# A change to a kernel

A Trainium2 kernel in raw Bass. Each change is traced through the code before it is run; then its result is given, and at the end why.

## The inputs

From the reference program:

~~~python
D_MODEL = 1024
BATCH = 1
SEQ = 256
DEPTH = 2
DEC_BATCH = 8
DEC_SEQ = 1
PAST_LEN = 2048
PAGE_SIZE = 128
SSD_HEADS = 16
SSD_HEAD_DIM = 64
SSD_INNER = SSD_HEADS * SSD_HEAD_DIM
SSD_GROUPS = 2
SSD_STATE = 128
SSD_CONV_DIM = SSD_INNER + 2 * SSD_GROUPS * SSD_STATE
CONV_WIDTH = 4
CHUNK = 128
LRU_HEADS = 16
LRU_BLOCK = 64
LRU_WIDTH = LRU_HEADS * LRU_BLOCK
LRU_C = 8.0
MIX_WIDTH = SSD_INNER + LRU_WIDTH
IN_WIDTH = SSD_INNER + SSD_CONV_DIM + SSD_HEADS + 2 * LRU_WIDTH
D_FF = 2816
N_EXPERTS = 8
TOP_K = 2
D_FF_EXPERT = 3584
N_DENSE = (DEPTH + 1) // 2
N_MOE = DEPTH // 2
EPS = 1e-6
kernel_name = "hymba_ssd_rglru_moe_step"
~~~

The reference program's inputs, by name, type and shape:

~~~text
x_prompt: float32 [1, 256, 1024]
x_sample: float32 [8, 1, 1024]
state_ssd: float32 [2, 8, 16, 64, 128]
state_ssd_conv: float32 [2, 8, 3, 1536]
state_lru: float32 [2, 8, 1024]
state_lru_conv: float32 [2, 8, 3, 1024]
ln_mix: float32 [2, 1024]
w_in: float32 [2, 1024, 4624]
ssd_conv_w: float32 [2, 4, 1536]
ssd_conv_b: float32 [2, 1536]
ssd_dt_bias: float32 [2, 16]
ssd_A_log: float32 [2, 16]
ssd_D: float32 [2, 16]
ssd_norm: float32 [2, 1024]
lru_conv_w: float32 [2, 4, 1024]
lru_conv_b: float32 [2, 1024]
lru_w_a: float32 [2, 16, 64, 64]
lru_b_a: float32 [2, 1024]
lru_w_x: float32 [2, 16, 64, 64]
lru_b_x: float32 [2, 1024]
lru_lambda: float32 [2, 1024]
lru_norm: float32 [2, 1024]
w_out: float32 [2, 2048, 1024]
ln_ffn: float32 [2, 1024]
ffn_w_gate: float32 [1, 1024, 2816]
ffn_w_up: float32 [1, 1024, 2816]
ffn_w_down: float32 [1, 2816, 1024]
moe_w_router: float32 [1, 1024, 8]
moe_w_gate: float32 [1, 8, 1024, 3584]
moe_w_up: float32 [1, 8, 1024, 3584]
moe_w_down: float32 [1, 8, 3584, 1024]
ln_final: float32 [1024]
~~~

## The kernel

This version passes the check below. Parts that the changes do not touch are left out, as marked.

~~~python
from contextlib import ExitStack
import concourse.bass as bass
from concourse import mybir
P = 128
F32 = mybir.dt.float32
F32R = mybir.dt.float32r
I32 = mybir.dt.int32
ALU = mybir.AluOpType
ACT = mybir.ActivationFunctionType
AX = mybir.AxisListType
LAYERS = 2
D = 1024
KD = D // P
TP, NB = 256, 8
T = TP + NB
Q = 128
# ... lines 17 to 24 left out
NE, FE = 8, 3584
STEPS = FE // 512
EPS = 1e-6
LRU_C = 8.0
TINY = 1e-30
# ... lines 30 to 37 stand in the diff
JOBS = NE * PASSES
PA = dict(ln_mix=0, conv_w=8, conv_b=56, ssd_norm=68, lru_norm=76, ln_ffn=84, b_a=92, b_x=100, lam=108)
# ... lines 40 to 47 left out
    def add(self, bank, *name):
        assert name not in self.where, name
        self.where[name] = (bank, self.count[bank])
        self.count[bank] += 1
BA, BB, BN, Q0, Q1, Q2, Q3, Q4 = range(8)
# ... lines 53 to 67 left out
def plan_fills():
    pl = BankPlan()
# ... lines 70 to 73 left out
    samples = [0] * LAYERS
# ... lines 75 to 81 left out
    for l in range(LAYERS):
# ... lines 83 to 134 left out
        if l == 0:
            for m in range(0, FT, 2):
                for kind in ("fg", "fu"):
                    for i in range(2):
                        tile(kind, m + i)
            for m in range(KD):
                tile("fd", m)
# ... lines 142 to 148 stand in the diff
        pl.add(Q3 + i, "gather", i)
    return pl
PLAN = plan_fills()
def dense_units():
    units = []
    def proj(kind, w, l, col, m_tiles, k_parts, last):
# ... lines 155 to 159 left out
        for kind, col, n in (("xbc", COL_XBC, XBC), ("xl", COL_XL, XT), ("z", COL_Z, XT), ("gate", COL_GATE, XT)):
# ... lines 161 to 185 left out
STREAM = expert_stream()
PER_JOB = len(STREAM)
# ... lines 188 to 191 left out
def trunk(nc, a, o):
    with ExitStack() as ctx:
        def sb(name, shape, dt=F32):
            return ctx.enter_context(nc.sbuf_tensor(name, shape, dt))
        def sem(name):
            return ctx.enter_context(nc.semaphore(name))
        bank = [ctx.enter_context(nc.psum_tensor(f"bank{i}", [P, 512], F32)) for i in range(8)]
        ident = sb("ident", [P, P])
        ones = sb("ones", [P, P])
# ... lines 201 to 203 left out
        before = sb("before", [P, P])
        iota = sb("iota", [P, P])
        low_index = sb("low_index", [P, NE, NE])
        valid = sb("valid", [P, 3])
        sam_bc = sb("sam_bc", [P, 2, 4 * P])
        eps = sb("eps", [P, 1])
        w_router = sb("w_router", [P, KD, NE])
# ... lines 211 to 220 left out
        most = sb("most", [P, 2])
        dts = sb("dts", [HEADS, 6, T])
        DT, DTA, CUM, DEC, WDEC = 4, 5, 0, 1, 2
# ... lines 224 to 235 left out
        hn = mixer_ctx.enter_context(nc.sbuf_tensor("hn", [P, KD, T], F32))
        gate_w = mixer_ctx.enter_context(nc.sbuf_tensor("gate_w", [P, 2, XT, P], F32))
        xT = mixer_ctx.enter_context(nc.sbuf_tensor("xT", [P, KD, T], F32))
        at = [0]
        space = [arena]
        def carve(*shape):
            n = 1
            for s in shape:
                n *= s
            ap = space[0][:, at[0]:at[0] + n]
            at[0] += n
            names = "abcd"[:len(shape)]
            if len(shape) == 1:
                return ap
            return ap.rearrange(f"p ({' '.join(names)}) -> p {' '.join(names)}",
                                **{k: s for k, s in zip(names, shape)})
        raw_seg = at[0]
        raw = carve(XBC, T + 3)
        at[0] = raw_seg
# ... lines 255 to 258 left out
        at[0] = xlraw_at
        ig = carve(XT, T)
        at[0] = xlraw_at
        stf = carve(XT, NS)
        at[0] = xlraw_at + XT * (T + 3)
# ... lines 264 to 270 left out
        at[0] = ygl_at
# ... lines 272 to 276 left out
        at[0] = dtxe_at
# ... lines 278 to 280 left out
        at[0] = r_at
        crow = carve(XBC * P)
        at[0] = r_at + XT * T
        th_at = at[0]
        th = carve(XT, T)
        at[0] = th_at
        lrow = carve(XT * P)
        at[0] = th_at + XT * T
# ... lines 289 to 293 left out
        at[0] = 0
# ... lines 295 to 298 left out
        def ffn(name, *shape, dt=F32R):
            return ffn_ctx.enter_context(nc.sbuf_tensor(name, [P, *shape], dt))
# ... lines 301 to 311 left out
        hn_hi = ffn("hn_hi", KD, T)
        ffn("squares_place", th_at + XT * T - 4 * UNIT - 2 * FT * T - KD * T, dt=F32)
# ... lines 314 to 325 stand in the diff
        cmp_a = carve(3, NE, NE)
        cmp_b = carve(3, NE, NE)
        ex = carve(3, NE)
        picked = carve(3, NE)
        gates = carve(3, NE)
        position = carve(3, NE)
        slot_of = carve(JOBS + 1, 3)
# ... lines 333 to 351 stand in the diff
        zeroed = sem("zeroed")
        par_landed = sem("par_landed")
# ... lines 354 to 360 left out
        dve_step = sem("dve_step")
        act_step = sem("act_step")
        pool_step = sem("pool_step")
        sq_ready = sem("sq_ready")
        hn_ready = sem("hn_ready")
# ... lines 366 to 402 left out
        mix_lo_ready = sem("mix_lo_ready")
        lam_step = sem("lam_step")
# ... lines 405 to 411 stand in the diff
        hi_ready = sem("hi_ready")
        lo_ready = sem("lo_ready")
        at_hi_ready = sem("at_hi_ready")
        xg_hi_ready = sem("xg_hi_ready")
        acc_done = sem("acc_done")
# ... lines 417 to 420 left out
        selm_ready = sem("selm_ready")
        ysb_ready = sem("ysb_ready")
        y_ready = sem("y_ready")
        gfin_landed = sem("gfin_landed")
        y_out = sem("y_out")
# ... lines 426 to 443 left out
            return par[:, l, c0:c0 + 288].rearrange("p (b k m) -> p k m b", b=NB, k=3)[:, k]
        def lru_state_cols(l, k):
# ... lines 446 to 452 stand in the diff
            return (i - len(UNITS)) % RING
        landed0 = [sum(slot_of_unit(i) == s for i in range(len(UNITS))) for s in range(RING)]
        def unit_used(eng, j):
            if j in HALVES:
                eng.wait_ge(half_used, HALVES.index(j) + 1)
            else:
                b, n = fill(*UNITS[SPLIT[j]][5])
                eng.wait_ge(full[b], n + 1)
# ... lines 461 to 480 left out
        def load_parameters(eng, l):
            np_loads = 0
            def rows(view, tile, r0, n):
# ... lines 484 to 504 left out
        def _(sp):
            for i, (w, l, k0, kn, c, last, cols) in enumerate(UNITS):
                if i - RING in SPLIT:
                    sp.wait_ge(flo_ready, SPLIT.index(i - RING) + 1)
                elif i >= RING:
                    b, n = fill(*UNITS[i - RING][5])
                    sp.wait_ge(full[b], n + 1)
# ... lines 512 to 516 left out
            def load(slot, view, e, k0, kn, c, cn):
                dst = wring[:, slot, :].rearrange("p (k n) -> p k n", k=kn)
                src = view[bass.ds(e, 1), :, k0:k0 + kn, c:c + cn].rearrange("a p k n -> p (a k) n")
                sp.dma_start(dst, src).then_inc(w_landed[slot], 16)
            def job(e, j, first):
                for p, (mat, s, h) in enumerate(STREAM):
                    if first and p < RING:
                        sp.wait_ge(flo_ready, len(SPLIT) - RING + p + 1)
                    else:
                        sp.wait_ge(lo_ready, j * PER_JOB + p - RING + 1)
# ... lines 527 to 542 left out
        def _(pool):
# ... lines 544 to 547 left out
            nc.gpsimd.memset(ident[:, :], 0.0).then_inc(pool_step, 1)
            nc.gpsimd.memset(ones[:, :], 1.0).then_inc(pool_step, 1)
            nc.gpsimd.memset(low_index[:, :, :], 1.0).then_inc(pool_step, 1)
            nc.gpsimd.memset(valid[:, :], 1.0).then_inc(pool_step, 1)
            nc.gpsimd.memset(gate_w[:, :, :, :], 0.0).then_inc(zeroed, 1)
            pool.wait_ge(pool_step, 4)
            for dst, src, op, fill_with, base, pattern, mult in (
                    (ident[:, :], ident[:, :], ALU.not_equal, 1.0, 0, [[-1, P]], 1),
# ... lines 556 to 562 stand in the diff
            nc.gpsimd.memset(mean_g[:, :], 1.0 / 512).then_inc(consts_ready, 1)
            nc.gpsimd.memset(eps[:, :], EPS).then_inc(consts_ready, 1)
# ... lines 565 to 570 left out
            for l in range(LAYERS):
                if l:
                    b, n = fill("gx", l - 1, XT - 1)
                    pool.wait_ge(full[b], n + 1)
                    b, n = fill("dt", l - 1)
                    pool.wait_ge(full[b], n + 1)
                    b, n = fill("fd", KD - 1)
                    pool.wait_ge(full[b], n + 1)
# ... lines 579 to 591 left out
                for i in range(5):
                    b, n = fill("rows", l, i)
                    pool.wait_ge(evac[b], n + 1)
# ... lines 595 to 598 left out
                for i in range(2):
                    b, n = fill("final", l, i)
                    pool.wait_ge(evac[b], n + 1)
# ... lines 602 to 627 left out
                for i in range(2):
                    b, n = fill("hrows", l, i)
                    pool.wait_ge(evac[b], n + 1)
                pool.dma_start(lru_p[l], hrow[0:1, :]).then_inc(hrows_out, 16)
                pool.dma_start(lru_s[l], hrow[1:9, :]).then_inc(hrows_out, 16)
                for half, src in enumerate((ygl, ysz)):
                    for i in range(XT):
                        k = XT * (1 - half) + i
                        pool.wait_ge(mix_hi_ready, 16 * l + XT * half + i + 1)
                        nc.gpsimd.tensor_tensor(mix_lo[:, k], src[:, i, :], mix_hi[:, k].bitcast(F32), ALU.subtract
                                                ).then_inc(mix_lo_ready, 1)
            pool.wait_ge(hrows_out, LAYERS * 32)
            b, n = fill("logits")
# ... lines 641 to 652 stand in the diff
            pool.wait_ge(final_out, LAYERS * 16)
            pool.wait_ge(hrows_out, LAYERS * 32)
            for q in range(2):
                pool.wait_ge(st_stored[q], LAYERS * 64)
        @block.tensor
        def _(pe):
            def begin(*name):
                b, n = fill(*name)
                if n:
                    pe.wait_ge(evac[b], n)
                return bank[b]
            def done(ins, *name):
                ins.then_inc(full[fill(*name)[0]], 1)
            def evacuated(*name):
                b, n = fill(*name)
                pe.wait_ge(evac[b], n + 1)
            def mm(out, lhsT, rhs, start=True, stop=True):
                return nc.tensor.matmul(out, lhsT, rhs, start=start, stop=stop)
            def flip(out, in_):
                k = in_.shape[0]
                return nc.tensor.transpose(out, in_, ident[0:k, 0:k])
# ... lines 674 to 734 left out
            for l in range(LAYERS):
# ... lines 736 to 787 left out
                for i in range(5):
                    out = begin("rows", l, i)
                    src = raw if i < 3 else xlraw
# ... lines 791 to 891 left out
            out = begin("logits")
# ... lines 893 to 915 stand in the diff
            done(ins, "rank")
            def gather(bank_ready, filled):
                for i in range(2):
# ... lines 919 to 930 stand in the diff
            gather(lambda i: begin("gather", i), lambda ins, i: done(ins, "gather", i))
            def product(out, a_hi, a_lo, slot, cols, start, stop):
                for i, (x, w) in enumerate(((a_hi, w_hi), (a_lo, w_hi), (a_hi, w_lo))):
                    ins = mm(out, x, w[:, slot, cols], start=start and i == 0, stop=stop and i == 2)
                return ins
            def gate_or_up(b, j, p, n):
                pe.wait_ge(evac[b], moe0[b] + n)
                for h in range(2):
                    pe.wait_ge(lo_ready, j * PER_JOB + p + h + 1)
# ... lines 940 to 943 left out
                    ins.then_inc(split_used if h == 0 else full[b], 1)
            def transposes(s, n):
                pe.wait_ge(evac[U_BANK], moe0[U_BANK] + n + 1)
                pe.wait_ge(evac[T_BANK], moe0[T_BANK] + n)
                for i in range(4):
                    ins = flip(bank[T_BANK][:, i * P:(i + 1) * P], act_h[:, s % 2, i * P:(i + 1) * P])
                ins.then_inc(full[T_BANK], 1)
            def down(s, j, p, n):
                pe.wait_ge(evac[T_BANK], moe0[T_BANK] + n + 1)
                for k in range(4):
                    if k % 2 == 0:
                        pe.wait_ge(lo_ready, j * PER_JOB + p + k // 2 + 1)
                    c = slice(k * P, (k + 1) * P)
                    for h in range(2):
                        ins = product(bank[Y_BANKS[h]][:, :], at_hi[:, s % 2, c], at_lo[:, s % 2, c],
                                      (p + k // 2) % SPLITS, slice(1024 * (k % 2) + 512 * h, 1024 * (k % 2) + 512 * h + 512),
                                      s == 0 and k == 0, s == STEPS - 1 and k == 3)
# ... lines 961 to 975 stand in the diff
                    if s == 0:
                        for b in X_BANKS:
                            pe.wait_ge(evac[b], moe0[b] + j)
                    gate_or_up(G_BANK, j, STREAM.index(("g", s, 0)), n)
                    if s > 0:
# ... lines 981 to 990 stand in the diff
                    b = X_BANKS[i]
# ... lines 992 to 1005 stand in the diff
            jobs = nc.values_load(passes[0:1, 0:1], engines=[PE], min_val=NE, max_val=JOBS)
            with nc.If(jobs > NE):
                with pe.Fori(NE, JOBS) as j:
# ... lines 1009 to 1017 stand in the diff
                b, n = fill(*name)
                act.wait_ge(full[b], n + 1)
                return bank[b]
            def evacd(ins, *name):
                ins.then_inc(evac[fill(*name)[0]], 1)
            def evacuated(*name):
                b, n = fill(*name)
                act.wait_ge(evac[b], n + 1)
            def f(out, in_, fn=ACT.Copy, **kw):
                return nc.scalar.activation(out, in_, fn, **kw)
# ... lines 1028 to 1045 left out
            for m in range(KD):
                evacuated("x", m)
                f(sq[:, m], xT[:, m], ACT.Square).then_inc(sq_ready, 1)
            for l in range(LAYERS):
# ... lines 1050 to 1057 left out
                for m in range(XBC + 1):
                    if m < XBC:
                        evacd(f(raw[:, m, 3:], filled("xbc", l, m)[:, 0:T]), "xbc", l, m)
                    if m > 0:
                        act.wait_ge(conv_ready, 22 * l + m)
                        f(xc[:, m - 1, 0:TP], xc[:, m - 1, 0:TP], ACT.Silu).then_inc(xc_ready, 1)
                act.wait_ge(conv_ready, 22 * l + 13)
                f(xc[:, :, TP:T], xc[:, :, TP:T], ACT.Silu).then_inc(xc_ready, 1)
# ... lines 1066 to 1072 left out
                for c in range(NC):
                    f(dts[:, DEC, c * Q:(c + 1) * Q], dts[:, CUM, c * Q:(c + 1) * Q], ACT.Exp, scale=-1.0,
                      bias=dts[:, CUM, (c + 1) * Q - 1:(c + 1) * Q])
                f(sdt[:, 0:NB], dts[:, DTA, TP:T], ACT.Exp)
                f(dts[:, 3, 0:1], dts[:, CUM, TP - 1:TP], ACT.Exp).then_inc(dec_ready, 1)
# ... lines 1078 to 1118 left out
                for m in range(XT):
# ... lines 1120 to 1122 left out
                    if m == INTRA_AT:
                        act.wait_ge(mult_arg, l + 1)
                        f(th[:, :, :], th[:, :, :], ACT.Sqrt).then_inc(mult_ready, 1)
# ... lines 1126 to 1138 left out
                def squares(dst, src, ready, count, done_):
                    act.wait_ge(ready, count)
                    f(dst, src, ACT.Square).then_inc(done_, 1)
# ... lines 1142 to 1152 left out
                for q, j in enumerate(OUT[l]):
                    if q % 2:
                        for m in (q - 1, q):
                            evacuated("out", l, m)
                            f(sq[:, m], xT[:, m], ACT.Square).then_inc(sq_ready, 1)
# ... lines 1158 to 1161 left out
                if l == 0:
                    ffn_region_free(act)
                    for k in range(KD):
                        act.wait_ge(hn_ready, 8 + k + 1)
                        f(hn_hi[:, k], hn[:, k]).then_inc(hn_hi_ready, 1)
                    for i, j in enumerate(FFN):
# ... lines 1168 to 1180 left out
                        if w == "ffn_w_down" and i % 2:
                            m = last[1]
# ... lines 1183 to 1189 stand in the diff
                mat, s, h = STREAM[p]
                n = j * STEPS + s + 1
                if h == 0:
                    act.wait_ge(split_used, j * (PER_JOB // 2) + p // 2 + 1)
                elif mat == "d":
                    act.wait_ge(down_done, n)
                else:
                    b = G_BANK if mat == "g" else U_BANK
                    act.wait_ge(full[b], moe0[b] + n)
            def split(j, p, first=False):
                if not first:
                    used(j, p - SPLITS)
                slot = p % RING
                act.wait_ge(w_landed[slot], 16 * (landed0[slot] + j * (PER_JOB // RING) + p // RING + 1))
                f(w_hi[:, p % SPLITS, :], wring[:, slot, :]).then_inc(hi_ready, 1)
            act.wait_ge(hrows_out, LAYERS * 32)
            for q in range(2):
# ... lines 1207 to 1216 stand in the diff
                filled("gather", i)
                high_part(i)
            def job(j, more):
                for p in range(SPLITS, PER_JOB + SPLITS):
                    if p < PER_JOB:
# ... lines 1222 to 1224 left out
                    mat, s, h = STREAM[p - SPLITS]
                    n = j * STEPS + s
                    if (mat, h) == ("g", 1):
                        if s > 0:
                            act.wait_ge(full[T_BANK], moe0[T_BANK] + n)
                            f(at_hi[:, (s - 1) % 2], bank[T_BANK][:, :]).then_inc(at_hi_ready, 1)
                        f(act_g[:, s % 2, :], bank[G_BANK][:, :], ACT.Silu).then_inc(evac[G_BANK], 1)
                    if (mat, s, h) == ("d", STEPS - 2, 1):
                        act.wait_ge(full[T_BANK], moe0[T_BANK] + n + 2)
                        f(at_hi[:, (STEPS - 1) % 2], bank[T_BANK][:, :]).then_inc(at_hi_ready, 1)
                        for i, b in enumerate(X_BANKS):
# ... lines 1236 to 1243 stand in the diff
                job(j, True)
            job(NE - 1, False)
            act.wait_ge(passes_ready, 1)
            jobs = nc.values_load(passes[0:1, 0:1], engines=[ACTE], min_val=NE, max_val=JOBS)
            with nc.If(jobs > NE):
                for p in range(SPLITS):
                    split(NE, p)
                with act.Fori(NE, JOBS - 1) as j:
                    job(j, True)
# ... lines 1253 to 1264 stand in the diff
            steps = [0]
            V = nc.vector
            def link(ins):
                steps[0] += 1
                ins.then_inc(dve_step, 1)
                dve.wait_ge(dve_step, steps[0])
            def filled(*name):
                b, n = fill(*name)
                dve.wait_ge(full[b], n + 1)
                return bank[b]
            def evacd(ins, *name):
                ins.then_inc(evac[fill(*name)[0]], 1)
            def evacuated(*name):
                b, n = fill(*name)
                dve.wait_ge(evac[b], n + 1)
            def stt(out, in0, scalar, in1, op0=ALU.mult, op1=ALU.add):
                return V.scalar_tensor_tensor(out=out, in0=in0, scalar=scalar, in1=in1, op0=op0, op1=op1)
            def tt(out, in0, in1, op):
                return V.tensor_tensor(out, in0, in1, op)
# ... lines 1284 to 1302 left out
            def normed(name, l, gain):
                evacuated(*name)
                link(V.reciprocal(rs[:, 0, :], rs[:, 0, :]))
                for k in range(KD):
                    stt(hn[:, k, :], xT[:, k, :], col(l, PA, gain, k), rs[:, 0, :], ALU.mult, ALU.mult
                        ).then_inc(hn_ready, 1)
# ... lines 1309 to 1316 left out
            def conv_sample(l, src, dst, table, w, b, tiles, state):
# ... lines 1318 to 1325 left out
                tt(dst[:, :, TP:T], t0, over(cols(b, 0), NB), ALU.add).then_inc(conv_ready, 1)
# ... lines 1327 to 1346 left out
            for l in range(LAYERS):
# ... lines 1348 to 1411 left out
                for g in range(GROUPS):
                    evacuated("state", l, 0, g)
                    hs = slice(512 * g, 512 * g + 512)
# ... lines 1415 to 1480 left out
                tt(ysz[:, :, 0:TP], ysz[:, :, 0:TP], xc[:, 0:XT, 0:TP], ALU.mult).then_inc(yssd_ready, 1)
# ... lines 1482 to 1498 left out
                tt(ysz[:, :, TP:T], ysz[:, :, TP:T], xc[:, 0:XT, TP:T], ALU.mult).then_inc(yssd_ready, 1)
# ... lines 1500 to 1519 left out
                if l == 0:
                    for k in range(KD):
                        dve.wait_ge(hn_hi_ready, k + 1)
                        tt(hn_lo[:, k], hn[:, k], hn_hi[:, k].bitcast(F32), ALU.subtract).then_inc(hn_lo_ready, 1)
                    for i, j in enumerate(FFN):
                        w, last = UNITS[SPLIT[j]][0], UNITS[SPLIT[j]][5]
                        if w == "ffn_w_up":
                            for m in (last[1] - 1, last[1]):
# ... lines 1528 to 1530 left out
                                tt(rs[:, 1 + m % 2, :], silu_t[:, m % 2, :], filled("fu", m)[:, 0:T], ALU.mult
                                   ).then_inc(evac[fill("fu", m)[0]], 1)
# ... lines 1533 to 1537 left out
                        if w == "ffn_w_up":
                            for m in (last[1] - 1, last[1]):
                                dve.wait_ge(hid_hi_ready, m + 1)
                                tt(hid_lo[:, m, :], rs[:, 1 + m % 2, :], hid_hi[:, m, :].bitcast(F32), ALU.subtract
                                   ).then_inc(hid_lo_ready, 1)
            def split(j, p):
                dve.wait_ge(hi_ready, j * PER_JOB + p + 1)
                tt(w_lo[:, p % SPLITS, :], wring[:, p % RING, :], w_hi[:, p % SPLITS, :].bitcast(F32), ALU.subtract
                   ).then_inc(lo_ready, 1)
            for q in range(2):
# ... lines 1548 to 1556 stand in the diff
                l_e = over(logit[:, t, :], NE)
                tt(cmp_a[:, t], l_f, l_e, ALU.is_gt)
                ins = tt(cmp_b[:, t], l_f, l_e, ALU.is_equal)
# ... lines 1560 to 1563 left out
            link(V.reduce_sum(picked[:, :, :], cmp_a[:, :, :, :], AX.X))
            link(V.tensor_scalar(picked[:, :, :], picked[:, :, :], float(1.5), None, ALU.is_lt))
# ... lines 1566 to 1576 stand in the diff
            link(V.reduce_sum(gsum[:, :], gates[:, :, :], AX.X))
            link(V.tensor_scalar(gsum[:, :], gsum[:, :], TINY, None, ALU.max))
# ... lines 1579 to 1585 stand in the diff
            V.tensor_scalar(passes[0:1, 0:1], most[0:1, 1:2], float(NE), None, ALU.add).then_inc(passes_ready, 1)
            link(V.memset(slot_of[:, JOBS:JOBS + 1, :], -1.0))
            link(V.memset(picked_of[:, JOBS:JOBS + 1, :], 0.0))
            link(V.memset(gate_of[:, JOBS:JOBS + 1, :], 0.0))
            for p in range(PASSES):
                js = slice(p * NE, (p + 1) * NE)
# ... lines 1592 to 1628 stand in the diff
                   ).then_inc(evac[T_BANK], 1)
            def job(j, more):
                for p in range(SPLITS, PER_JOB + SPLITS):
                    if p < PER_JOB:
                        split(j, p)
                    mat, s, h = STREAM[p - SPLITS]
                    n = j * STEPS + s
                    if (mat, h) == ("g", 1) and s > 0:
                        low_part(s - 1, n - 1)
                    if (mat, h) == ("u", 1):
                        dve.wait_ge(evac[G_BANK], moe0[G_BANK] + n + 1)
# ... lines 1640 to 1664 stand in the diff
            jobs = nc.values_load(passes[0:1, 0:1], engines=[DVE], min_val=NE, max_val=JOBS)
            with nc.If(jobs > NE):
                for p in range(SPLITS):
                    split(NE, p)
                with dve.Fori(NE, JOBS - 1) as j:
                    job(j, True)
# ... lines 1671 to 1685 stand in the diff
        'ffn_w_up', 'ffn_w_down', 'moe_w_router', 'moe_w_gate', 'moe_w_up', 'moe_w_down', 'ln_final']
_OUTS = [(1, TP, D), (NB, 1, D), (LAYERS, 1, HEADS, HD, NS), (LAYERS, 1, 3, 1536), (LAYERS, 1, D),
         (LAYERS, 1, 3, D), (LAYERS, NB, HEADS, HD, NS), (LAYERS, NB, 3, 1536), (LAYERS, NB, D), (LAYERS, NB, 3, D)]
# ... lines 1689 to 1693 left out
    arrays, ins, outs = {}, {}, []
# ... lines 1695 to 1697 left out
        ins[name] = nc.dram_tensor(f"in_{name}", v.shape, mybir.dt.from_np(v.dtype), kind="ExternalInput").ap()
# ... lines 1699 to 1703 left out
~~~

## The check

Each version is built for the chip and then run in the instruction-level simulator with its race detector on. The run must end, and the outputs must be finite and agree with the reference within bounds. A version can fail by a data race, a semaphore race, a deadlock, NaN or inf, wrong values, a read of memory that it has not written, or a refusal by the build. The simulator fills memory that was never written with NaN and refuses most reads of bytes that still belong to an earlier tile.

## Change 1, to the kernel above

~~~diff
--- before.py
+++ after.py
@@ -30,8 +30,8 @@
 RING = 6
 UNIT = 2048
 SPLITS = 3
-SLOTS = P
-SCATTERS = 7
+SLOTS = P - NB
+S_FILLS = 5
 PAR_LOADS = 2 * 17
 SP, PE, ACTE, DVE = (mybir.EngineType.SP, mybir.EngineType.PE, mybir.EngineType.Activation, mybir.EngineType.DVE)
 PASSES = 3
@@ -142,7 +142,8 @@
     pl.add(Q0, "logits")
     for t in range(3):
         for h in range(2):
-            pl.add(Q1 + (2 * t + h) % 4, "hntok", t, h)
+            if t < 2:
+                pl.add(Q1 + (2 * t + h) % 4, "hntok", t, h)
             pl.add((BA, BB)[(tiles[0] + h) % 2], "xtokf", t, h)
     pl.add(Q0, "rank")
     for i in range(2):
@@ -314,12 +315,12 @@
         hn_lo = ffn("hn_lo", KD, T)
         silu_t = ffn("silu_t", 2, T, dt=F32)
         ffn_ctx.close()
-        moe_arena = sb("moe_arena", [P, 13300])
+        moe_arena = sb("moe_arena", [P, 14100])
         space[0] = moe_arena
         at[0] = 0
-        hntok = carve(3, D)
+        hntok = carve(2, D)
         acc = carve(3, D)
-        ysb = carve(D)
+        outt = carve(3, D)
         act_g = carve(2, 512)
         act_h = carve(2, 512)
         logit = carve(3, NE)
@@ -333,19 +334,21 @@
         picked_of = carve(JOBS + 1, 3)
         gate_of = carve(JOBS + 1, 3)
         cur = carve(3, 3)
-        sel_m = carve(3, P)
-        sel_g = carve(3, P)
-        sct = carve(3, P)
+        sel_m = carve(2, P)
+        gslot = carve(1)
         m1 = carve(3)
         gsum = carve(3)
-        outt = hntok
         gfin = carve(D)
         ssum = carve(3)
         square_t = carve(D)
-        assert at[0] <= 13300, at[0]
+        assert at[0] <= 14100, at[0]
+        sct = sb("sct", [P, 2, P], F32R)
         w_hi, w_lo = (sb(n, [P, SPLITS, UNIT], F32R) for n in ("w_hi", "w_lo"))
+        sb("to_hn", [P, 556])
+        at_hi, at_lo = (sb(n, [P, 2, 4 * P], F32R) for n in ("at_hi", "at_lo"))
+        sb("to_gate_w", [P, 64])
         xg_hi, xg_lo = (sb(n, [P, 2, 4 * P], F32R) for n in ("xg_hi", "xg_lo"))
-        at_hi, at_lo = (sb(n, [P, 2, 4 * P], F32R) for n in ("at_hi", "at_lo"))
+        ysb_hi, ysb_lo = (sb(n, [P, D], F32R) for n in ("ysb_hi", "ysb_lo"))
         full = [sem(f"full{i}") for i in range(8)]
         evac = [sem(f"evac{i}") for i in range(8)]
         consts_ready = sem("consts_ready")
@@ -405,7 +408,9 @@
         z_ready = sem("z_ready")
         yssd_ready = sem("yssd_ready")
         ylru_ready = sem("ylru_ready")
-        selg_ready = sem("selg_ready")
+        y_free = sem("y_free")
+        tail_full = sem("tail_full")
+        xs_ready = sem("xs_ready")
         sct_zero = sem("sct_zero")
         down_done = sem("down_done")
         split_used = sem("split_used")
@@ -446,7 +451,10 @@
             c0 = PA_ROWS + PB_ROWS + 288
             return par[:, l, c0:c0 + 192].rearrange("p (b k m) -> p k m b", b=NB, k=3)[:, k]
         moe0 = PLAN.count
+        TOK0 = (0, P, T - P)
+        ROWS = (slice(0, P), slice(0, P), slice(96, P))
         G_BANK, U_BANK, T_BANK, S_BANK = BA, BB, BN, Q0
+        TAIL_BANKS = (BA, BB, BN, Q0)
         Y_BANKS, X_BANKS = (Q1, Q2), (Q3, Q4)
         block = ctx.enter_context(nc.Block())
         def slot_of_unit(i):
@@ -556,7 +564,7 @@
                     (causal[:, :], ones[:, :], ALU.is_ge, 0.0, 0, [[1, P]], -1),
                     (before[:, :], ones[:, :], ALU.is_gt, 0.0, 0, [[1, P]], -1),
                     (low_index[:, :, :], low_index[:, :, :], ALU.is_gt, 0.0, 0, [[1, NE], [-1, NE]], 0),
-                    (valid[:, 2:3], valid[:, 2:3], ALU.is_ge, 0.0, NB - 1, [[0, 1]], -1)):
+                    (valid[:, 2:3], valid[:, 2:3], ALU.is_ge, 0.0, NB - P, [[0, 1]], 1)):
                 nc.gpsimd.affine_select(out=dst, in_=src, compare_op=op, fill=fill_with, base=base,
                                         pattern=pattern, channel_multiplier=mult).then_inc(consts_ready, 1)
             nc.gpsimd.memset(mean_d[:, :], 1.0 / D).then_inc(consts_ready, 1)
@@ -641,12 +649,12 @@
             pool.wait_ge(evac[b], n + 1)
             pool.dma_start(gfin[:, :], a["ln_final"].rearrange("(a n) -> a n", a=1).to_broadcast([P, D])
                            ).then_inc(gfin_landed, 16)
-            for t in range(3):
-                pool.wait_ge(y_ready, t + 1)
+            for i, t in enumerate((2, 0, 1)):
+                pool.wait_ge(y_ready, i + 1)
                 if t < 2:
                     pool.dma_start(o[0][0, t * P:(t + 1) * P, :], outt[:, t, :]).then_inc(y_out, 16)
                 else:
-                    pool.dma_start(o[1].rearrange("b a d -> (b a) d"), outt[0:NB, 2, :]).then_inc(y_out, 16)
+                    pool.dma_start(o[1].rearrange("b a d -> (b a) d"), outt[P - NB:P, 2, :]).then_inc(y_out, 16)
             pool.wait_ge(y_out, 48)
             pool.wait_ge(copies_out, 32)
             pool.wait_ge(rows_out, LAYERS * 64)
@@ -893,23 +901,23 @@
             pe.wait_ge(hn_ready, 32)
             pe.wait_ge(heads_landed, 64)
             for t in range(3):
-                n = P if t < 2 else NB
                 for k in range(KD):
-                    ins = mm(out[0:n, t * NE:(t + 1) * NE], hn[:, k, t * P:t * P + n], w_router[:, k, :],
+                    ins = mm(out[:, t * NE:(t + 1) * NE], hn[:, k, TOK0[t]:TOK0[t] + P], w_router[:, k, :],
                              start=k == 0, stop=k == KD - 1)
             done(ins, "logits")
             for t in range(3):
-                n = P if t < 2 else NB
                 for h in range(2):
                     for kind, src in (("hntok", hn), ("xtokf", xT)):
+                        if kind == "hntok" and t == 2:
+                            continue
                         out = begin(kind, t, h)
                         for i in range(4):
-                            ins = flip(out[0:n, i * P:(i + 1) * P], src[:, 4 * h + i, t * P:t * P + n])
+                            ins = flip(out[:, i * P:(i + 1) * P], src[:, 4 * h + i, TOK0[t]:TOK0[t] + P])
                         done(ins, kind, t, h)
             out = begin("rank")
             pe.wait_ge(picks_ready, 1)
-            for t in range(4):
-                terms = [(ones, i) for i in range(min(t, 3))] + ([(before, t)] if t < 3 else [])
+            for t in range(3):
+                terms = [(ones, i) for i in range(t)] + ([(before, t)] if t < 2 else [])
                 for n, (w, i) in enumerate(terms):
                     ins = mm(out[:, t * NE:(t + 1) * NE], w[:, :], picked[:, i, :],
                              start=n == 0, stop=n == len(terms) - 1)
@@ -919,12 +927,11 @@
                     out = bank_ready(i)
                     for q in range(4):
                         d0 = (4 * i + q) * P
-                        for t in range(3):
-                            n = P if t < 2 else NB
-                            ins = mm(out[:, q * P:(q + 1) * P], hntok[0:n, t, d0:d0 + P], sel_m[0:n, t, :],
-                                     start=t == 0, stop=t == 2)
+                        for t in range(2):
+                            ins = mm(out[:, q * P:(q + 1) * P], hntok[:, t, d0:d0 + P], sel_m[:, t, :],
+                                     start=t == 0, stop=t == 1)
                     filled(ins, i)
-            for t in range(3):
+            for t in range(2):
                 for h in range(2):
                     evacuated("hntok", t, h)
             pe.wait_ge(selm_ready, 1)
@@ -961,15 +968,20 @@
                     if k == 1:
                         ins.then_inc(split_used, 1)
                 ins.then_inc(down_done, 1)
-            def scatter(p, n, last_adds=0):
+            def scatter(out, p):
                 t, h = p // 2, p % 2
-                rows = P if t < 2 else NB
-                if last_adds:
-                    pe.wait_ge(acc_done, last_adds)
-                else:
-                    pe.wait_ge(evac[S_BANK], moe0[S_BANK] + n)
-                mm(bank[S_BANK][0:rows, :], sct[:, t, 0:rows], ysb[:, 512 * h:512 * h + 512]
-                   ).then_inc(full[S_BANK], 1)
+                for i, y in enumerate((ysb_hi, ysb_lo)):
+                    ins = mm(out[:, :], sct[:, t, :], y[:, 512 * h:512 * h + 512], start=i == 0, stop=i == 1)
+                return ins
+            def slots_back(j):
+                pe.wait_ge(evac[S_BANK], moe0[S_BANK] + S_FILLS * j + 4)
+                out = bank[S_BANK]
+                for t in range(2):
+                    flip(out[:, t * P:(t + 1) * P], sel_m[:, t, :])
+                for t in range(3):
+                    ins = mm(out[:, 2 * P:2 * P + 1], sel_m[:, t, :] if t < 2 else ident[:, :], cur[:, 2, t:t + 1],
+                             start=t == 0, stop=t == 2)
+                ins.then_inc(full[S_BANK], 1)
             def job(j):
                 for s in range(STEPS):
                     n = j * STEPS + s
@@ -981,10 +993,14 @@
                         transposes(s - 1, n - 1)
                     gate_or_up(U_BANK, j, STREAM.index(("u", s, 0)), n)
                     if s == 1:
-                        pe.wait_ge(ysb_ready, 2 * j + 1)
+                        pe.wait_ge(y_free, j + 1)
                     if s > 0:
                         down(s - 1, j, STREAM.index(("d", s - 1, 0)), n - 1)
-                        scatter(s - 1, j * SCATTERS + s - 1)
+                    if 0 < s < 5:
+                        pe.wait_ge(evac[S_BANK], moe0[S_BANK] + S_FILLS * j + s - 1)
+                        scatter(bank[S_BANK], s - 1).then_inc(full[S_BANK], 1)
+                    if s == 5:
+                        slots_back(j)
                 transposes(STEPS - 1, j * STEPS + STEPS - 1)
                 pe.wait_ge(selm_ready, j + 2)
                 def ready(i):
@@ -992,14 +1008,9 @@
                     pe.wait_ge(evac[b], moe0[b] + j)
                     return bank[b]
                 gather(ready, lambda ins, i: ins.then_inc(full[X_BANKS[i]], 1))
-                pe.wait_ge(selg_ready, j + 1)
-                pe.wait_ge(evac[S_BANK], moe0[S_BANK] + j * SCATTERS + 6)
-                for t in range(3):
-                    n = P if t < 2 else NB
-                    ins = flip(bank[S_BANK][:, t * P:t * P + n], sel_g[0:n, t, :])
-                ins.then_inc(full[S_BANK], 1)
                 down(STEPS - 1, j, STREAM.index(("d", STEPS - 1, 0)), j * STEPS + STEPS - 1)
             pe.wait_ge(sct_zero, 1)
+            pe.wait_ge(xs_ready, 2)
             with pe.Fori(0, NE) as j:
                 job(j)
             pe.wait_ge(passes_ready, 1)
@@ -1009,9 +1020,9 @@
                     job(j)
             with nc.Else():
                 pe.wait_ge(passes_ready, 1)
-            pe.wait_ge(ysb_ready, 2 * jobs + 1)
-            for p in range(6):
-                scatter(p, jobs * SCATTERS + p, last_adds=p)
+            pe.wait_ge(y_free, jobs + 1)
+            for p in range(4):
+                scatter(bank[TAIL_BANKS[p]], p).then_inc(tail_full, 1)
         @block.scalar
         def _(act):
             def filled(*name):
@@ -1183,7 +1194,8 @@
                             evacuated("fd", m)
                             f(sq[:, m], xT[:, m], ACT.Square).then_inc(sq_ready, 1)
             def high_part(i):
-                return f(xg_hi[:, i], bank[X_BANKS[i]][:, :]).then_inc(xg_hi_ready, 1)
+                return f(xg_hi[:, i].rearrange("p (q s) -> p q s", s=P)[:, :, 0:SLOTS],
+                         bank[X_BANKS[i]].rearrange("p (q s) -> p q s", s=P)[:, :, 0:SLOTS]).then_inc(xg_hi_ready, 1)
             def used(j, p):
                 if p < 0:
                     j, p = j - 1, p + PER_JOB
@@ -1207,10 +1219,11 @@
                 act.wait_ge(st_stored[q], LAYERS * 64)
             for p in range(SPLITS):
                 split(0, p, first=True)
+            xs = hn[:, :, TP:T]
+            f(xg_hi.rearrange("p i (q s) -> p (i q) s", s=P)[:, :, SLOTS:P], xs).then_inc(xs_ready, 1)
             for t in range(3):
-                n = P if t < 2 else NB
                 for h in range(2):
-                    evacd(f(acc[0:n, t, 512 * h:512 * h + 512], filled("xtokf", t, h)[0:n, :]), "xtokf", t, h)
+                    evacd(f(acc[ROWS[t], t, 512 * h:512 * h + 512], filled("xtokf", t, h)[ROWS[t], :]), "xtokf", t, h)
             act.wait_ge(max_ready, 1)
             f(ex[:, :, :], ex[:, :, :], ACT.Exp).then_inc(lexp_ready, 1)
             for i in range(2):
@@ -1236,8 +1249,10 @@
                             act.wait_ge(full[b], moe0[b] + j + 1)
                             high_part(i)
                     if p == PER_JOB + SPLITS - 1:
+                        act.wait_ge(evac[S_BANK], moe0[S_BANK] + (j + 1) * S_FILLS)
                         for h in range(2):
-                            f(ysb[:, 512 * h:512 * h + 512], bank[Y_BANKS[h]][:, :]).then_inc(ysb_ready, 1)
+                            f(ysb_hi[:, 512 * h:512 * h + 512], bank[Y_BANKS[h]][:, :], scale=gslot[:, :]
+                              ).then_inc(ysb_ready, 1)
                     if p >= PER_JOB and more:
                         split(j, p)
             with act.Fori(0, NE - 1) as j:
@@ -1253,12 +1268,12 @@
                 job(JOBS - 1, False)
             with nc.Else():
                 act.wait_ge(passes_ready, 1)
-            for t in range(3):
-                n = P if t < 2 else NB
-                act.wait_ge(acc_done, 2 * t + 2)
-                f(square_t[0:n, :], acc[0:n, t, :], ACT.Square, accum_out=ssum[0:n, t:t + 1]).then_inc(act_step, 1)
-                act.wait_ge(act_step, 2 * t + 1)
-                f(ssum[0:n, t:t + 1], ssum[0:n, t:t + 1], ACT.Sqrt, scale=1.0 / D, bias=eps[0:n, :]
+            for i, t in enumerate((2, 0, 1)):
+                r = ROWS[t]
+                act.wait_ge(acc_done, max(1, 2 * i))
+                f(square_t[r, :], acc[r, t, :], ACT.Square, accum_out=ssum[r, t:t + 1]).then_inc(act_step, 1)
+                act.wait_ge(act_step, 2 * i + 1)
+                f(ssum[r, t:t + 1], ssum[r, t:t + 1], ACT.Sqrt, scale=1.0 / D, bias=eps[r, :]
                   ).then_inc(act_step, 1)
         @block.vector
         def _(dve):
@@ -1548,9 +1563,7 @@
                 dve.wait_ge(st_stored[q], LAYERS * 64)
             split(0, 0)
             out = filled("logits")
-            link(V.memset(logit[:, :, :], 0.0))
-            V.tensor_copy(logit[:, 0:2, :], out[:, 0:2 * NE].rearrange("p (t e) -> p t e", e=NE))
-            evacd(V.tensor_copy(logit[0:NB, 2, :], out[0:NB, 2 * NE:3 * NE]), "logits")
+            evacd(V.tensor_copy(logit[:, :, :], out[:, 0:3 * NE].rearrange("p (t e) -> p t e", e=NE)), "logits")
             evacuated("logits")
             for t in range(3):
                 l_f = logit[:, t, :].unsqueeze(1).broadcast_to([P, NE, NE])
@@ -1566,11 +1579,13 @@
             tt(picked[:, :, :], picked[:, :, :], over(valid[:, :], NE), ALU.mult).then_inc(picks_ready, 1)
             link(V.reduce_max(m1[:, :], logit[:, :, :], AX.X))
             tt(ex[:, :, :], logit[:, :, :], over(m1[:, :], NE), ALU.subtract).then_inc(max_ready, 1)
-            for t in range(3):
-                n = P if t < 2 else NB
+            dve.wait_ge(xs_ready, 1)
+            samples = xg_hi.rearrange("p i (q s) -> p (i q) s", s=P)[:, :, SLOTS:P]
+            tt(xg_lo.rearrange("p i (q s) -> p (i q) s", s=P)[:, :, SLOTS:P], hn[:, :, TP:T], samples.bitcast(F32),
+               ALU.subtract).then_inc(xs_ready, 1)
+            for t in range(2):
                 for h in range(2):
-                    evacd(V.tensor_copy(hntok[0:n, t, 512 * h:512 * h + 512], filled("hntok", t, h)[0:n, :]),
-                          "hntok", t, h)
+                    evacd(V.tensor_copy(hntok[:, t, 512 * h:512 * h + 512], filled("hntok", t, h)[:, :]), "hntok", t, h)
             dve.wait_ge(lexp_ready, 1)
             dve.wait_ge(picks_ready, 1)
             link(tt(gates[:, :, :], ex[:, :, :], picked[:, :, :], ALU.mult))
@@ -1579,7 +1594,7 @@
             link(V.reciprocal(gsum[:, :], gsum[:, :]))
             link(tt(gates[:, :, :], gates[:, :, :], over(gsum[:, :], NE), ALU.mult))
             out = filled("rank")
-            link(V.reduce_max(most[:, 0:1], out[:, 3 * NE:4 * NE], AX.X))
+            link(V.reduce_max(most[:, 0:1], out[:, 2 * NE:3 * NE], AX.X))
             evacd(V.tensor_copy(position[:, :, :], out[:, 0:3 * NE].rearrange("p (t e) -> p t e", e=NE)), "rank")
             evacuated("rank")
             link(V.tensor_scalar(most[:, 1:2], most[:, 0:1], float(SLOTS), float(JOBS - NE), ALU.is_gt, ALU.mult))
@@ -1592,37 +1607,45 @@
                 V.tensor_scalar(slot_of[:, js, :].rearrange("p e t -> p t e"), position[:, :, :], float(-SLOTS * p),
                                 None, ALU.add)
                 V.tensor_copy(picked_of[:, js, :].rearrange("p e t -> p t e"), picked[:, :, :])
-                ins = V.tensor_copy(gate_of[:, js, :].rearrange("p e t -> p t e"), gates[:, :, :])
-            V.memset(ysb[:, :], 0.0).then_inc(ysb_ready, 1)
-            V.memset(sct[:, :, :], 0.0).then_inc(sct_zero, 1)
+                V.tensor_copy(gate_of[:, js, 0:2].rearrange("p e t -> p t e"), gates[:, 0:2, :])
+                if p == 0:
+                    V.tensor_copy(gate_of[:, js, 2:3].rearrange("p e t -> p t e"), gates[:, 2:3, :])
+                else:
+                    V.memset(gate_of[:, js, 2:3], 0.0)
+            V.memset(sel_m[:, :, :], 0.0)
+            V.memset(sct[:, :, :].bitcast(F32), 0.0).then_inc(sct_zero, 1)
             dve.wait_ge(sct_zero, 1)
             def choose(j):
                 for i, table in enumerate((slot_of, picked_of, gate_of)):
                     ins = V.tensor_copy(cur[:, i, :].unsqueeze(1), table[:, bass.ds(j, 1), :])
                 ins.then_inc(cur_ready, 1)
                 dve.wait_ge(cur_ready, j + 1)
-                for t in range(3):
-                    ins = V.tensor_scalar(sel_m[:, t, :], iota[:, :], cur[:, 0, t:t + 1], cur[:, 1, t:t + 1],
-                                          ALU.is_equal, ALU.mult)
+                for t in range(2):
+                    ins = V.tensor_scalar(sel_m[:, t, 0:SLOTS], iota[:, 0:SLOTS], cur[:, 0, t:t + 1],
+                                          cur[:, 1, t:t + 1], ALU.is_equal, ALU.mult)
                 ins.then_inc(selm_ready, 1)
-            def gated(j):
-                dve.wait_ge(selm_ready, j + 1)
-                for t in range(3):
-                    ins = V.tensor_scalar(sel_g[:, t, :], sel_m[:, t, :], cur[:, 2, t:t + 1], None, ALU.mult)
-                ins.then_inc(selg_ready, 1)
             choose(0)
-            gated(0)
             for p in range(1, SPLITS):
                 split(0, p)
+            def low_slots(i, out):
+                cut = lambda x: x.rearrange("p (q s) -> p q s", s=P)[:, :, 0:SLOTS]
+                return tt(cut(xg_lo[:, i]), cut(out), cut(xg_hi[:, i]).bitcast(F32), ALU.subtract)
             for i in range(2):
                 dve.wait_ge(xg_hi_ready, i + 1)
-                evacd(tt(xg_lo[:, i], filled("gather", i)[:, :], xg_hi[:, i].bitcast(F32), ALU.subtract), "gather", i)
-            def add_back(p, n):
+                evacd(low_slots(i, filled("gather", i)), "gather", i)
+            def add_back(out, p):
                 t, h = p // 2, p % 2
-                rows = P if t < 2 else NB
-                dve.wait_ge(full[S_BANK], moe0[S_BANK] + n + 1)
-                v = acc[0:rows, t, 512 * h:512 * h + 512]
-                return tt(v, v, bank[S_BANK][0:rows, :], ALU.add)
+                v = acc[:, t, 512 * h:512 * h + 512]
+                return tt(v, v, out[:, :], ALU.add)
+            def results(j):
+                for h in range(2):
+                    dve.wait_ge(ysb_ready, 2 * j + h + 1)
+                    hs = slice(512 * h, 512 * h + 512)
+                    stt(ysb_lo[:, hs], bank[Y_BANKS[h]][:, :], gslot[:, :], ysb_hi[:, hs].bitcast(F32), ALU.mult,
+                        ALU.subtract)
+                    v = acc[ROWS[2], 2, hs]
+                    ins = stt(v, bank[Y_BANKS[h]][ROWS[2], :], gslot[ROWS[2], :], v, ALU.mult, ALU.add)
+                ins.then_inc(y_free, 1)
             def low_part(s, n):
                 dve.wait_ge(at_hi_ready, n + 1)
                 tt(at_lo[:, s % 2], bank[T_BANK][:, :], at_hi[:, s % 2].bitcast(F32), ALU.subtract
@@ -1640,25 +1663,30 @@
                         dve.wait_ge(full[U_BANK], moe0[U_BANK] + n + 1)
                         tt(act_h[:, s % 2, :], act_g[:, s % 2, :], bank[U_BANK][:, :], ALU.mult
                            ).then_inc(evac[U_BANK], 1)
-                    if (mat, h) == ("d", 1) and s < STEPS - 1:
-                        add_back(s, j * SCATTERS + s).then_inc(evac[S_BANK], 1)
-                    if (mat, s, h) == ("d", 2, 1):
+                    if (mat, h) == ("d", 1) and s < 5:
+                        dve.wait_ge(full[S_BANK], moe0[S_BANK] + j * S_FILLS + s + 1)
+                        if s < 4:
+                            add_back(bank[S_BANK], s).then_inc(evac[S_BANK], 1)
+                    if (mat, s, h) == ("d", 4, 1):
+                        V.tensor_copy(gslot[:, :], bank[S_BANK][:, 2 * P:2 * P + 1])
+                        V.tensor_copy(sct[:, :, :], bank[S_BANK][:, 0:2 * P].rearrange("p (t n) -> p t n", t=2)
+                                      ).then_inc(evac[S_BANK], 1)
+                        dve.wait_ge(evac[S_BANK], moe0[S_BANK] + (j + 1) * S_FILLS)
                         choose(j + 1)
                     if (mat, s, h) == ("d", STEPS - 2, 1):
                         low_part(STEPS - 1, n + 1)
                         for i, b in enumerate(X_BANKS):
                             dve.wait_ge(xg_hi_ready, 2 * j + 2 + i + 1)
-                            tt(xg_lo[:, i], bank[b][:, :], xg_hi[:, i].bitcast(F32), ALU.subtract
-                               ).then_inc(evac[b], 1)
-                        dve.wait_ge(full[S_BANK], moe0[S_BANK] + j * SCATTERS + 7)
-                        V.tensor_copy(sct[:, 0:2, :], bank[S_BANK][:, 0:2 * P].rearrange("p (t n) -> p t n", t=2))
-                        V.tensor_copy(sct[:, 2, 0:NB], bank[S_BANK][:, 2 * P:2 * P + NB]).then_inc(evac[S_BANK], 1)
-                        gated(j + 1)
+                            low_slots(i, bank[b]).then_inc(evac[b], 1)
+                    if p == PER_JOB + SPLITS - 1:
+                        results(j)
                     if p >= PER_JOB and more:
                         split(j, p)
             for t in range(3):
                 for h in range(2):
                     evacuated("xtokf", t, h)
+            V.memset(ysb_hi[:, :].bitcast(F32), 0.0)
+            V.memset(ysb_lo[:, :].bitcast(F32), 0.0).then_inc(y_free, 1)
             with dve.Fori(0, NE - 1) as j:
                 job(j, True)
             job(NE - 1, False)
@@ -1671,15 +1699,15 @@
                 job(JOBS - 1, False)
             with nc.Else():
                 dve.wait_ge(passes_ready, 1)
-            for p in range(6):
-                add_back(p, jobs * SCATTERS + p).then_inc(acc_done, 1)
+            for p in range(4):
+                dve.wait_ge(tail_full, p + 1)
+                add_back(bank[TAIL_BANKS[p]], p).then_inc(acc_done, 1)
             dve.wait_ge(gfin_landed, 16)
-            for t in range(3):
-                n = P if t < 2 else NB
-                dve.wait_ge(act_step, 2 * t + 2)
-                link(V.reciprocal(ssum[0:n, t:t + 1], ssum[0:n, t:t + 1]))
-                stt(outt[0:n, t, :], acc[0:n, t, :], ssum[0:n, t:t + 1], gfin[0:n, :], ALU.mult, ALU.mult
-                    ).then_inc(y_ready, 1)
+            for i, t in enumerate((2, 0, 1)):
+                r = ROWS[t]
+                dve.wait_ge(act_step, 2 * i + 2)
+                link(V.reciprocal(ssum[r, t:t + 1], ssum[r, t:t + 1]))
+                stt(outt[r, t, :], acc[r, t, :], ssum[r, t:t + 1], gfin[r, :], ALU.mult, ALU.mult).then_inc(y_ready, 1)
 _INS = ['x_prompt', 'x_sample', 'state_ssd', 'state_ssd_conv', 'state_lru', 'state_lru_conv', 'ln_mix', 'w_in',
         'ssd_conv_w', 'ssd_conv_b', 'ssd_dt_bias', 'ssd_A_log', 'ssd_D', 'ssd_norm', 'lru_conv_w', 'lru_conv_b',
         'lru_w_a', 'lru_b_a', 'lru_w_x', 'lru_b_x', 'lru_lambda', 'lru_norm', 'w_out', 'ln_ffn', 'ffn_w_gate',
~~~

### Trace

1. Hunk by hunk.
- Constants: `SLOTS` goes 128 to 120, and `SCATTERS` 7 becomes `S_FILLS` 5.
- Plan: no "hntok" fill for t = 2.
- Buffers: `hntok` has two tiles, `outt` its own room, and `gslot` is new. `sct` becomes F32R. `ysb_hi/lo` replace `ysb`. Pads `to_hn` and `to_gate_w` place `at_*`, `xg_*` and `ysb_*`.
- Semaphores: `y_free`, `tail_full` and `xs_ready` come, and `selg_ready` goes.
- `TOK0`, `ROWS`, `valid`: the third tile is tokens 136..263, with the samples on partitions 120..127.
- Pool: outputs go in order 2, 0, 1.
- PE: whole 128-token tiles, two-tile gather, F32R scatter, `slots_back`, a four-scatter tail.
- ACT: new read of `hn` into `xg_hi`, `high_part` cut to 120 slots, `ysb_hi` scaled by `gslot`, reordered end.
- DVE: `xg_lo` samples, `low_slots`, `results`, new `add_back`, `sct`/`gslot` copies, reordered end.

2. Do the indices of the third tile agree? T = 264, so `TOK0[2]` = 136, and tokens 256..263 land on partitions 120..127. `valid` keeps -120 + p >= 0, hence p >= 120. `ROWS[2]` is 96..127, a 32-partition quadrant, and the store takes `outt[P - NB:P, 2, :]`. Rows 96..119 hold finite prompt tokens and are never stored. These agree.

3. Rank: t = 0 gets `before@0`, t = 1 gets `ones@0 + before@1`, t = 2 gets `ones@0 + ones@1`, the count of prompt picks. `most` reads `out[:, 2 * NE:3 * NE]`, which is that total. Three passes of 120 slots hold 360, above 256. Sample positions are not used, since `choose` fills only t < 2. No fault.

4. Arena: hntok 2048, acc 3072, outt 3072, act_g and act_h 2048 make 10240. Router pieces are about 750, sel_m 256, gfin and square_t 2048. The sum is near 13300, below 14100.

5. What do the new operands overlay? `at_hi/at_lo` are 2048 words and the 64-word pad makes 2112, the size of `hn` (8 * 264). `xg_hi/lo` are 2048, the size of `gate_w`. `ysb_hi/lo` are 2048 of the 2112 of `xT`. The names and sizes point to that layout; the allocator lines are partly left out.
`ysb` is zeroed after `evacuated("xtokf", t, h)`, so PE has finished with `xT`. `at_hi` is written after `full[T_BANK]`, which PE raises after `pe.wait_ge(xs_ready, 2)`, so both sample reads of `hn` are finished. Those orders hold.

6. S_BANK counts, job 0: scatters at s = 1..4 wait moe0 + 0, 1, 2, 3, and `slots_back` at s = 5 waits moe0 + 4. DVE at ("d", 0..3, 1) waits full moe0 + 1..4 and adds; at ("d", 4, 1) it waits moe0 + 5, copies `gslot` and `sct`, and brings evac to moe0 + 5. Job 3: 15..18, then 19, ending at 20. The last job of eight ends at 40. Five fills and five evacuations per job, so no deadlock here.

7. Can `sct`, `sel_m`, `cur` be overwritten under PE? The DVE copy follows the full count of `slots_back`, issued after all four scatters; the TensorE page says MATMULs complete in program order. `choose(j + 1)` comes after the same wait. Closed.

8. `slots_back`: two flips fill columns 0..255. The column-256 group then starts with `start=t == 0`. The Trainium skill's PSUM page says a first_mm clears bits and not data, so the flipped blocks survive. The result is each slot's gate, with `ident @ cur[:, 2, 2]` adding sample gates on 120..127. Columns 120..127 of `sel_m` stay zero from the memset, so those rows of `sct` are zero. Values look right.

9. `ysb`: ACT waits evac moe0 + 5(j + 1) before overwriting `ysb_hi`, so this job's scatters are done and `gslot` is set. DVE waits ysb_ready 2j + h + 1 before reading Y bank h; ACT may then be on the other bank. `y_free` goes 1 after the memset and j + 2 after `results(j)`; PE at s = 1 of job j waits j + 1 before `down(0)` writes the Y banks. Tail waits jobs + 1. All close.

10. Tail: four scatters to BA, BB, BN, Q0 after `y_free`, which DVE raises after all its waits on those banks. ACT waits acc_done 1, 2, 4 for tiles 2, 0, 1. Tile 2 is finished before any `acc_done` increment on the in-order DVE. No hole.

11. Now the new read on ACT: `xs = hn[:, :, TP:T]`, then `f(xg_hi..., xs).then_inc(xs_ready, 1)`. Who writes those bytes last? `normed` on DVE: `stt(hn[:, k, :], ...).then_inc(hn_ready, 1)`, eight per norm, two norms per layer, so the router's `hn` is complete at hn_ready 32. PE has that wait, `pe.wait_ge(hn_ready, 32)`. Does ACT?

12. ACT's waits before the read: `hrows_out` at LAYERS * 32, `st_stored[q]`, then `split(0, p, first=True)` for p = 0, 1, 2. With `first` the call to `used` is skipped, leaving `w_landed[slot]`. The printed `hn_ready` wait on ACT is under `if l == 0`, `8 + k + 1`, at most 16.

13. Could one of those imply hn_ready 32? `hrows_out` and `st_stored` count stores of mixer states, issued before the output projection's norm. `w_landed` follows SP's wait `flo_ready >= len(SPLIT) - RING + p + 1`; for p = 2 that is len(SPLIT) - 3, a low-part split of a dense unit, which precedes the final norm. So none covers the last `normed`.

14. Does ACT's own program order help? ACT's squares, and the step whose "evac" DVE awaits in `normed` (`evacuated(*name)`), come before the norm, so they order ACT before DVE, not DVE before ACT. Lines 1158 to 1161 are left out; nothing printed shows a wait for 32 there.

15. Timing: after the norm's input, DVE runs a reciprocal and eight 264-wide `stt`, while ACT runs three 2048-wide copies. In time the writes probably finish first, but nothing orders them; the architecture page says engines synchronise only through semaphores. The DVE read for `xg_lo` is different: it is on the writer's own engine, after many waits. Its `dve.wait_ge(xs_ready, 1)` orders it after ACT, and does not help ACT.

16. Weighing: counts, banks, overlays and arithmetic hold. One fault stands: ACT reads columns 256..263 of `hn` with no wait on the layer-1 `ln_ffn` writes from DVE. An unordered write and read of the same SBUF bytes should be reported by the race detector on any schedule, before wrong values could appear. The forecast is a data race on `hn`, with the residual doubt lying in the four unseen ACT lines.

Verdict before the run: it fails with a data race (chance of passing: 12 in 100).

### Result

The version failed with a data race.

~~~text
RaceCondition: Single-core race (core 0)
WRITE(hn) without proper synchronization with prior op READ(hn) which is Activation instruction #582, but this WRITE is only synchronized with Activation instructions through #578.
Prior Instruction I-8485 : ACT Activation out=[dt.float32r@xg_hi_set+120:[[1024, 128], [128, 8], [1, 8]]] in=[dt.float32@hn_set+256:[[2112, 128], [264, 8], [1, 8]], 0, 1, 0] func=ActivationFunctionType.Copy  update:S[xs_ready]++1
Current Instruction I-10853 : DVE TensorScalarPtr wait:S[dve_step]>=217 out=[dt.float32@hn_set:[[2112, 128], [1, 264]]] in=[dt.float32@xT_set:[[2112, 128], [1, 264]], dt.float32@par_set+784:[[1400, 128], [1, 1]], dt.float32@rs_set:[[792, 128], [1, 264]]] op0=AluOpType.mult reverse0=False op1=AluOpType.mult reverse1=False apply_transpose=False is_tensor_scalar_addr=False is_scalar_tensor_tensor=True is_tensor_tensor_scan=False negate_second_output=False  update:S[hn_ready]++1
~~~

## Trying a fix

Steps 11 to 14 found this fault. The read is Activation #582, I-8485, on `hn_set+256`; the write is I-10853, an `stt` of `normed` raising `hn_ready`. A repair can make ACT wait for all 32 increments, as PE does, before reading `xs`.

~~~diff
--- before.py
+++ after.py
@@ -1220,4 +1220,5 @@
             for p in range(SPLITS):
                 split(0, p, first=True)
+            act.wait_ge(hn_ready, 32)
             xs = hn[:, :, TP:T]
             f(xg_hi.rearrange("p i (q s) -> p (i q) s", s=P)[:, :, SLOTS:P], xs).then_inc(xs_ready, 1)
~~~

Each norm raises `hn_ready` eight times, and four norms give exactly 32, the count PE already awaits. The new wait therefore places the read after every layer-1 write of `hn`. DVE can reach 32 because the squares and evacuations that its norm needs precede this wait on ACT, and the first three high parts are issued before it too. The remaining risk is a second race in the overlays or left-out lines that the first error hid. Chance of passing: 85 in 100.

The patched version failed with a data race.

~~~text
RaceCondition: Single-core race (core 0)
WRITE(xg_lo) without proper synchronization with prior op READ(xT) which is PE instruction #3477, but this WRITE is only synchronized with PE instructions through #3472.
Prior Instruction I-5692 :  PE Matmult wait:S[evac0]>=93 out=[dt.float32@bank0_set:[[512, 128], [1, 128]]] in=[dt.float32@ident_set:[[128, 128], [1, 128]], dt.float32@xT_set:[[2112, 128], [1, 128]]] start_tensor_calc=True stop_tensor_calc=True is_transpose=True tile_size=(128, 128) tile_position=(0, 0) 
Current Instruction I-10889 : DVE TensorTensor wait:S[xs_ready]>=1 out=[dt.float32r@xg_lo_set+120:[[1024, 128], [128, 8], [1, 8]]] in=[dt.float32@hn_set+256:[[2112, 128], [264, 8], [1, 8]], dt.float32@xg_hi_set+120:[[1024, 128], [128, 8], [1, 8]]] op=AluOpType.subtract  update:S[xs_ready]++1
~~~

### A second try, on top of the first

The first race is gone; this one was hidden behind it. DVE's sample subtraction, I-10889, writes `xg_lo` while PE's transpose I-5692, #3477, has read `xT` unordered; DVE is synchronized only through #3472. So `xg_lo` overlaps `xT`, and step 5 was wrong to place it only on `gate_w`. Rounding of the odd-sized allocations is a likely reason, but the allocator lines are left out. The transpose belongs to the "xtokf" fills. ACT evacuates those after it raises `xs_ready`, so count 1 covers none of them. DVE awaits the "xtokf" evacuations only later, before clearing `ysb_hi`. The repair tried here puts all six before the sample write. Waiting there needs no guess about the shift, unlike changing a pad. The low parts written by `low_slots` follow PE's gathers, which come after every such transpose.

~~~diff
--- before.py
+++ after.py
@@ -1581,4 +1581,7 @@
             link(V.reduce_max(m1[:, :], logit[:, :, :], AX.X))
             tt(ex[:, :, :], logit[:, :, :], over(m1[:, :], NE), ALU.subtract).then_inc(max_ready, 1)
+            for t in range(3):
+                for h in range(2):
+                    evacuated("xtokf", t, h)
             dve.wait_ge(xs_ready, 1)
             samples = xg_hi.rearrange("p i (q s) -> p (i q) s", s=P)[:, :, SLOTS:P]
~~~

Each "xtokf" evacuation follows PE's fill, so the sample write then follows every transpose that reads `xT`. No cycle appears: PE's four "hntok" fills use four different banks and need no "hntok" evacuation among themselves, while ACT empties "xtokf" before waiting on `max_ready`. The old waits are then already met. The risk is a further overlap from the same shift, at `xg_hi`, `at_hi` or `ysb_lo`, or wrong values not yet reached. Chance of passing: 77 in 100.

The patched version passed the check.

The run confirms that both orders now hold and reports no further race behind them; it was not run on a chip. The patch cures both faults but leaves `xg_lo` on part of `xT`. It gives up the overlap of DVE's "hntok" copies with the "xtokf" evacuations, and makes DVE's later "xtokf" wait redundant. The rounding behind the shift is a guess at left-out lines; the pad `to_hn` is the likely place to mend it.

## Why change 1 failed

The rule comes from the code and the architecture page: engines synchronise only through semaphores, so ACT needs a wait that can be met only after DVE's writes, either on DVE's own semaphore or on one that another engine raises after such a wait. In the passing kernel that ACT read did not exist, and PE, which also reads `hn` there, has `pe.wait_ge(hn_ready, 32)`.

The second fault falls under the same rule for memory that is used twice: the first write to the new buffer has to follow the last use of the old one, whatever engine makes it. Before the change, what DVE wrote to `xg_lo` came only after `filled("gather", i)`, and PE issues the gathers after its transposes of `xT`. The sample write is the first to go ahead of them.

A chip has the same missing orders. `xg_hi` could hold old or mixed values; `xg_lo` subtracts what was stored, so the likely harm there is lost precision. An early sample write to `xg_lo` could replace values of `xT` that a transpose has yet to read, and so spoil `acc`; neither was run on a chip.

The trace in hindsight. The forecast was right. Steps 11 to 14 decided it, by taking ACT's waits one at a time and finding none that reaches 32. Step 15 is false in "In time the writes probably finish first": the message lists the READ as prior and the WRITE as current. It also cleared the DVE sample step as "on the writer's own engine", which looks at its read of `hn` and not at where it writes. Step 14 left lines 1158 to 1161 open; the message settles that they do not supply the missing order. Step 5 rested on a guess, "The names and sizes point to that layout": the start addresses are not printed, and the second run shows that `xg_lo` reaches into `xT`. Its "Those orders hold" checked the first writes of `ysb` and `at_hi`, but not that of `xg_lo`. Step 16's "One fault stands" and "overlays" among what holds are therefore false; the first race hid the second.

To carry over. When a change gives an engine a new read of a buffer that another engine rewrites in every layer (here twice), look on the reading engine for a wait that can be met only after the last write, directly or through another engine's signal; a wait for it on another engine, here PE's 32, orders nothing for a reader that waits for no signal given after it. Where a buffer is moved over older ones whose addresses are not printed, check its first write against the last reads and writes of each neighbour too.
